# A change to a kernel

A Trainium2 kernel in raw Bass. Each change is traced through the code before it is run; then its result is given, and at the end why.

## The inputs

From the reference program:

~~~python
D_MODEL = 1024
BATCH = 1
SEQ = 256
DEPTH = 2
GDN_HEADS = 8
GDN_DK = 128
GDN_DV = 128
GDN_QK = GDN_HEADS * GDN_DK
GDN_WIDTH = GDN_HEADS * GDN_DV
GDN_CONV_CH = 2 * GDN_QK + GDN_WIDTH
CONV_WIDTH = 5
CHUNK = 64
DIFF_HEADS = 8
DIFF_DH = 64
DIFF_DV = 2 * DIFF_DH
DIFF_QK = DIFF_HEADS * 2 * DIFF_DH
DIFF_WIDTH = DIFF_HEADS * DIFF_DV
Q_BLOCK = 128
ROPE_THETA = 500000.0
ROPE_DIM = DIFF_DH // 4
EPS = 1e-6
_SEG = (GDN_QK, GDN_QK, GDN_WIDTH, 4 * GDN_HEADS, GDN_WIDTH,
        DIFF_QK, DIFF_QK, DIFF_WIDTH, DIFF_WIDTH, D_MODEL, D_MODEL)
N_IN = sum(_SEG)
SPLIT_IDX = tuple(sum(_SEG[:i + 1]) for i in range(len(_SEG) - 1))
DEPTH_2 = 1
MIX_WIDTH = D_MODEL
POOL_WIDTH = MIX_WIDTH // 2
POOL_WINDOWS = (2, 4, 8, 16)
N_POOL_GROUPS = len(POOL_WINDOWS)
POOL_GROUP_DIM = POOL_WIDTH // N_POOL_GROUPS
ATTN_WIDTH = MIX_WIDTH - POOL_WIDTH
HEAD_DIM = 64
N_ATTN_HEADS = ATTN_WIDTH // HEAD_DIM
DILATED_BRANCHES = ((128, 1), (512, 4), (2048, 16))
ATTN_BLOCK = 128
def setup_inputs(seed=0):
    out = dict(first_inputs(seed))
    for name, value in second_inputs(seed + 1).items():
        if name != "x":
            out[name + "_2"] = value
    return out
def setup_inputs(seed=0):
    import zlib
    import numpy as np
    out = dict(_drawn_inputs(seed))
    spreads = {}
    factors = {'diff_subln_w': 3.834,
     'b_router_2': 2.678,
     'b_gate_up_2': 8.0,
     'b_down_2': 8.0,
     'g_ple_2': 7.592}
    for name, (base, spread) in spreads.items():
        noise = np.random.default_rng([zlib.crc32(name.encode()), seed]).standard_normal(out[name].shape)
        drawn = base * np.exp(spread * noise) if base else spread * noise
        out[name] = __import__('jax').numpy.asarray(drawn.astype(out[name].dtype))
    for name, factor in factors.items():
        out[name] = (out[name] * factor).astype(out[name].dtype)
    return out
~~~

## The kernel

This version passes the check below. Parts that the changes do not touch are left out, as marked.

~~~python
import math
from contextlib import ExitStack
import numpy as np
import concourse.bass as bass
from concourse import mybir
F32 = mybir.dt.float32
I32 = mybir.dt.int32
ALU = mybir.AluOpType
ACT = mybir.ActivationFunctionType
AXX = mybir.AxisListType.X
P = 128
S = 256
NT = S // P
D = 1024
KC = D // P
DEPTH = 2
H = 8
PAIRS = 4
NB = 512
CH = 3 * D
CB = CH // P
TAPS = 5
PAD = TAPS // 2
AB = 3 * D
Z_A = AB + 4 * H
Q_B = Z_A + D
Z_B = Q_B + 3 * D
GATES = Z_B + D
LEVELS = 7
EPS = 1e-6
NE = 32
TOPK = 4
CAP = 64
ROUNDS = S // CAP
SLOTS = 6
RING = 5
ROPE_HALF = 8
NEG = -1e30
DIFF_SCALE = 64 ** -0.5
C_ID, C_TRI, C_STRICT, C_IOTA, C_LVL = 0, 128, 384, 512, 640
C_MISC = C_LVL + LEVELS * 2 * P
C_N = C_MISC + 12
V_NORM, V_MIX, V_FFN, V_PLE, V_POOL, V_N = 0, 16, 24, 32, 40, 44
GDN_STEPS = 15
DIFF_STEPS = 6
LAYER_STEPS = 32
MERGE_STEPS = 8
# ... lines 48 to 85 left out
def block_kernel(nc, a, out):
    ctx = ExitStack()
    with ctx:
        def sb(name, shape, dt=F32):
            return ctx.enter_context(nc.sbuf_tensor(name, shape, dt))
        sems = {}
        def s(name):
            if name not in sems:
                sems[name] = ctx.enter_context(nc.semaphore(name))
            return sems[name]
        ONCE = {
# ... lines 97 to 100 left out
        def once(signal):
            return next(s(name) for name, signals in ONCE.items() if signal in signals)
        def await_once(eng, signal):
            for name, signals in ONCE.items():
                if signal in signals:
                    eng.wait_ge(s(name), signals.index(signal) + 1)
        class Steps:
            def __init__(self, eng, name):
                self.eng, self.sem, self.base, self.n = eng, s(name), 0, 0
            def start(self, base):
                self.base, self.n = base, 0
            def do(self, ins):
                self.n += 1
                ins.then_inc(self.sem, 1)
            def fence(self):
                self.eng.wait_ge(self.sem, self.base + self.n)
            def link(self, ins):
                self.do(ins)
                self.fence()
            def ended(self, n):
                assert self.n == n, (self.n, n)
        ds = bass.ds
        def unit_half(ap, u, v, odd):
            c = 1 << v
            e = odd ^ (u // 2)
            return ap[:, u * P:(u + 1) * P].rearrange("p (b e c) -> p b e c", e=2, c=c)[:, :, e, :]
        def half(ap, d, v, odd):
            c = 1 << v
            e = odd ^ d
            return ap[:, 2 * d * P:2 * (d + 1) * P].rearrange("p (b e c) -> p b e c", e=2, c=c)[:, :, e, :]
# ... lines 131 to 133 left out
        c_main = sb("c_main_sb", [P, C_N])
        ident = c_main[:, C_ID:C_ID + P]
# ... lines 136 to 145 left out
        small = sb("small", [P, 64])
        eps, one1, ss, rstd = small[:, 0:1], small[:, 1:2], small[:, 4:6], small[:, 6:8]
# ... lines 148 to 153 left out
        wab = sb("wab", [P, DEPTH * KC * 4 * H])
# ... lines 155 to 160 left out
        R_GDN, R_SUB, R_ALOG, R_DT, R_LAM, R_N = 0, 128, 256, 272, 288, 544
        rows = sb("rows", [P, DEPTH * R_N])
        rounds_i = sb("rounds_i", [P, 1], I32)
        rel = sb("rel", [33, H])
        pos_i = sb("pos_i", [P, NT], I32)
        scratch = nc.dram_tensor("bias_scratch", (H, P, NB), F32).ap()
        region = sb("region", [P, 19552 + KC * NB])
        def view(at, n):
            return region[:, at:at + n]
        qb, kb, vb = (view(n * NT * D, NT * D).rearrange("p (t c) -> p t c", t=NT) for n in range(3))
        XC = S + 2 * PAD
# ... lines 172 to 178 left out
        W0 = 12384
        def wk(n, k=1):
            return view(W0 + int(n * NB), int(k * NB))
        def units(ap):
            return ap.rearrange("p (u c) -> p u c", c=P)
# ... lines 184 to 219 left out
        XT = view(4096, 512).rearrange("p (k c) -> p k c", k=KC)
# ... lines 221 to 226 left out
        def te(at):
            return view(at, NT * NE).rearrange("p (t e) -> p t e", t=NT)
# ... lines 229 to 243 left out
        pb = [ctx.enter_context(nc.psum_tensor(f"bank{n}", [P, NB], F32)) for n in range(8)]
        block = ctx.enter_context(nc.Block())
        LAYER_TILES, seen = [], [0] * SLOTS
        for pos in range(26):
# ... lines 248 to 250 left out
        PER_LAYER = seen
        MIX_SLOTS = (4, 3, 2, 1, 0, 5)
        LOADED = [DEPTH * n + 1 for n in PER_LAYER]
        def slot_mem(slot):
            return ring[:, slot * KC * NB:(slot + 1) * KC * NB] if slot < RING else view(19552, KC * NB)
        def slot_w(slot):
            return slot_mem(slot).rearrange("p (k n) -> p k n", k=KC)
        def tile_src(l, pos):
            if pos < 6:
                c = pos * NB
            elif pos < 12:
                c = Q_B + (pos - 6) * NB
            elif pos < 16:
                c = (Z_A if pos < 14 else Z_B) + (pos % 2) * NB
            elif pos < 24:
                g, kind = divmod(pos - 16, 4)
                if kind % 2:
                    return a["w_pa" if kind == 1 else "w_pb"][l, :, g * NB:(g + 1) * NB]
                c = GATES + kind // 2 * D + g * NB
            else:
                return a["w_out"][l, :, (pos - 24) * NB:(pos - 23) * NB]
            return a["w_in"][l, :, c:c + NB]
        def tile_read(l, pos):
            if pos < 6:
                return "qkv_ps", l * 12 + 2 * (pos + 1)
            if pos < 12:
                return "seg_ps", l * 12 + 2 * (pos - 5)
            if pos < 16:
                return "z_ps", l * 8 + 2 * (pos - 11)
            if pos < 24:
                return "merge_ps1", l * 8 + pos - 15
            return "xo_ps", l * 4 + pos - 21
        lay = "(k p) n -> p k n"
        NCONST = 7 + DEPTH * 7 + 2
        @block.sync
        def _(sp):
            def load(dst, src, name, **kw):
                sp.dma_start(dst, src, **kw).then_inc(s(name), 16)
            load(c_main[:, :], a["c_main"], "const_in")
            load(x[:, :, :], a["x"][0].rearrange("(t p) c -> p t c", p=P), "const_in")
            load(wk(0)[V_NORM:V_MIX, 0:P], a["norm_w"].rearrange("l (k p) -> (l k) p", p=P), "const_in")
            for row, name in ((V_MIX, "g_mix_2"), (V_FFN, "g_ffn_2"), (V_PLE, "g_ple_2")):
                load(wk(0)[row:row + 8, 0:P], a[name].rearrange("l (k p) -> (l k) p", p=P), "const_in")
            load(wk(0)[V_POOL:V_N, 0:P], a["pool_scale_2"].rearrange("l (k p) -> (l k) p", p=P), "const_in")
            for l in range(DEPTH):
                load(wk(0)[0:TAPS * CB, (1 + l) * P:(2 + l) * P], a["conv_w"][l].rearrange("w (b p) -> (w b) p", p=P), "const_in")
                load(wab[:, l * 256:(l + 1) * 256].rearrange("p (k n) -> p k n", k=KC),
                     a["w_in"][l, :, AB:AB + 4 * H].rearrange(lay, p=P), "const_in")
                for off, n, src in ((R_GDN, P, a["gdn_norm_w"][l:l + 1, :]), (R_SUB, P, a["diff_subln_w"][l:l + 1, :]),
                                    (R_ALOG, 16, a["a_log"][l:l + 1].rearrange("o d h -> o (d h)")),
                                    (R_DT, 16, a["dt_bias"][l:l + 1].rearrange("o d h -> o (d h)")),
                                    (R_LAM, 256, a["diff_lambda"][l:l + 1].rearrange("o d h -> o (d h)"))):
                    load(rows[:, l * R_N + off:l * R_N + off + n], src.broadcast_to([P, n]), "const_in")
            load(rel[0:32, :], a["rel_bias_2"], "const_in")
            load(pos_i[:, :], a["positions"][0].rearrange("(t p) -> p t", p=P), "const_in", allow_slow_non_contiguous=True)
            read = {}
            def load_tile(dst, src, slot, reader):
                if slot in read:
                    sp.wait_ge(s(read[slot][0]), read[slot][1])
                load(dst, src, f"w_in_slot{slot}")
                read[slot] = reader
            for l in range(DEPTH):
                for pos in list(range(26)) if l == 0 else [1, 2, 3, 4, 0] + list(range(5, 26)):
                    slot = LAYER_TILES[pos][0]
                    load_tile(slot_w(slot), tile_src(l, pos).rearrange(lay, p=P), slot, tile_read(l, pos))
            sp.wait_ge(s("z_gated"), 8 * DEPTH)
            load(bucket, a["c_bucket"], "bucket_in")
            load(grow_l, a["final_norm_w"].rearrange("(o n) -> o n", o=1).broadcast_to([P, D]), "fnorm_in")
            for n in range(4):
                load_tile(slot_w(MIX_SLOTS[n]), a["w_in_2"][0, :, n * NB:(n + 1) * NB].rearrange(lay, p=P), MIX_SLOTS[n],
                          ("z2_ps", 2 * (n + 1)))
            read[5] = ("x_added", 4 * DEPTH)
            for n in range(2):
                load_tile(slot_w(MIX_SLOTS[4 + n]), a["w_out_2"][0, :, n * NB:(n + 1) * NB].rearrange(lay, p=P),
                          MIX_SLOTS[4 + n], ("xm_ps", n + 3))
            sp.wait_ge(s("x_added"), 4 * DEPTH)
# ... lines 327 to 333 left out
            for t in range(NT):
                src = bass.AP(scratch.tensor, 255 - t * P, [[NB - 1, P], [P * NB, H], [1, S]])
                load(bias2.rearrange("p (h t k) -> p h t k", h=H, t=NT)[:, :, t, :], src, "mix_in")
            def expert(e, i, slots=range(6)):
                for j in slots:
                    if i is None and j in read:
                        sp.wait_ge(s(read[j][0]), read[j][1])
                    if j < 4:
                        src = gate_up_src[ds(e * D + j * 256, 256), :]
                        dst = slot_mem(j).rearrange("p (k n) -> p k n", k=2)
                    else:
# ... lines 345 to 383 left out
        def _(pe):
            def w_wait(l, pos):
                slot, k = LAYER_TILES[pos]
                pe.wait_ge(s(f"w_in_slot{slot}"), 16 * (l * PER_LAYER[slot] + k + 1))
                return slot_w(slot)
            def transpose16(src, n):
                for kp in range(4):
                    for kk in range(2):
                        for t in range(NT):
                            last = pe.transpose(pb[kp][:, (2 * kk + t) * P:(2 * kk + t + 1) * P], src(t, 2 * kp + kk), ident)
                    last.then_inc(s("tr_ps"), 1)
                pe.wait_ge(s("tr_act"), 2 * (n + 1))
                pe.wait_ge(s("tr_dve"), 2 * (n + 1))
            def product(dst, lhs, w, n_k=KC):
                for k in range(n_k):
                    mm = pe.matmul(dst, lhs(k), w(k), start=(k == 0), stop=(k == n_k - 1))
                return mm
            def blk(ap):
                return lambda t, k: ap[:, t, k * P:(k + 1) * P]
            pe.wait_ge(s("const_in"), 16 * NCONST)
            await_once(pe, "ones_set")
            pe.transpose(pb[0][:, 0:V_N], wk(0)[0:V_N, 0:P], ident[0:V_N, 0:V_N])
            for l in range(DEPTH):
                last = pe.transpose(pb[1][:, l * P:l * P + TAPS * CB], wk(0)[0:TAPS * CB, (1 + l) * P:(2 + l) * P],
                                    ident[0:TAPS * CB, 0:TAPS * CB])
            last.then_inc(once("vec_ps"), 1)
            await_once(pe, "vec_sb")
            with pe.Fori(0, DEPTH) as l:
                pe.wait_ge(s("normed"), 2 * (l + 1))
                transpose16(blk(kb), 4 * l)
                for u in range(12):
                    if u % 2 == 0:
                        w = w_wait(l, u // 2)
                    if u >= 4:
                        pe.wait_ge(s("qkv_sb_act" if u % 2 == 0 else "qkv_sb_dve"), l * 6 + (u - 4) // 2 + 1)
                    for b in range(2):
                        c = (2 * (u % 2) + b) * P
                        mm = product(pb[u % 4][:, b * S:(b + 1) * S], lambda k: w[:, k, c:c + P], lambda k: hT[:, k, :])
                    mm.then_inc(s("qkv_ps"), 1)
                for t in range(NT):
                    mm = product(pb[6][:, t * 32:(t + 1) * 32], lambda k: hT[:, k, t * P:(t + 1) * P],
                                 lambda k: wab[:, ds(l * 256 + k * 32, 32)])
                mm.then_inc(s("ab_ps"), 1)
                def decay_rows(n):
                    pe.wait_ge(s("gd_gb"), 2 * n + 1)
                    for u in range(4):
                        mm = pe.matmul(pb[7][:, u * P:(u + 1) * P], gb[:, u, :], tri[:, u // 2, :], start=True, stop=True)
                    mm.then_inc(s("gd_rows_ps"), 1)
                def beta_rows(n):
                    pe.wait_ge(s("gd_gb"), 2 * n + 2)
                    pe.wait_ge(s("gd_diff"), n + 1)
                    for u in range(4):
                        mm = pe.matmul(pb[7][:, u * P:(u + 1) * P], bb[:, u, :], ident, start=True, stop=True)
                    mm.then_inc(s("gd_brow_ps"), 1)
                def norms(n):
                    pe.wait_ge(s("gd_sq"), n + 1)
                    pe.wait_ge(s("gd_bm"), n + 1)
                    pe.matmul(pb[7][:, :], ones[:, :], e3[:, 0:2 * S], start=True, stop=True).then_inc(s("gd_norm_ps"), 1)
                def kv_rows(n):
                    pe.wait_ge(s("gd_qkn"), 2 * (n + 1))
                    for t in range(NT):
                        pe.transpose(pb[7][:, t * P:(t + 1) * P], kTh[:, t * P:(t + 1) * P], ident)
                        mm = pe.transpose(pb[7][:, (2 + t) * P:(3 + t) * P], vTh[:, t * P:(t + 1) * P], ident)
                    mm.then_inc(s("gd_kv_ps"), 1)
                def gram(n, par):
                    pe.wait_ge(s("gd_kv"), n + 1)
                    for t in range(NT):
                        kt = kTh[:, t * P:(t + 1) * P]
                        pe.matmul(pb[7][:, t * P:(t + 1) * P], kt, kt, start=True, stop=True)
                        mm = pe.matmul(pb[7][:, (2 + t) * P:(3 + t) * P], kt, q2[par][:, t * P:(t + 1) * P], start=True, stop=True)
                    mm.then_inc(s("gd_kk_ps"), 1)
# ... lines 455 to 484 left out
                def z_part(j, t, parts):
                    for k in parts:
                        mm = pe.matmul(pb[3][:, :], hT[:, k, t * P:(t + 1) * P], ring[:, ds(j * (-KC * NB) + (3 * KC + k) * NB, NB)],
                                       start=(k == 0), stop=(k == KC - 1))
                    if parts[-1] == KC - 1:
                        mm.then_inc(s("z_ps"), 1)
                Z_PARTS = {3: [0, 1], 4: [2], 5: [3], 6: [4]}
                def scores(n):
                    pe.wait_ge(s("at_qkT"), n + 1)
                    for m in range(2):
                        for t in range(NT):
                            mm = pe.matmul(pb[5 + m][:, t * S:(t + 1) * S], qkTh[m * 64:(m + 1) * 64, t * P:(t + 1) * P],
                                           qkTh[m * 64:(m + 1) * 64, S:2 * S], start=True, stop=True)
                        mm.then_inc(s("at_s_ps"), 1)
# ... lines 499 to 698 left out
            def gather():
                for k in range(KC):
                    for t in range(NT):
                        mm = pe.matmul(pb[3][:, k * CAP:(k + 1) * CAP], h2[:, t, k * P:(k + 1) * P], P1[:, t, :],
                                       start=(t == 0), stop=(t == 1))
                mm.then_inc(s("gather_ps"), 1)
            def combine():
                for hf in range(2):
                    for t in range(NT):
                        mm = pe.matmul(pb[4 + 2 * t + hf][:, :], CT[hf * 64:(hf + 1) * 64, t, :], ysb[hf * 64:(hf + 1) * 64, :],
                                       start=False, stop=False, skip_group_check=True)
                mm.then_inc(s("combined"), 1)
# ... lines 711 to 776 left out
        def _(act):
            me = Steps(act, "act_steps")
            in_layer = Steps(act, "act_layer_steps")
            in_gdn = Steps(act, "act_prep_steps")
            in_head = Steps(act, "act_head_steps")
            def copies16(n, scale):
                for j, kp in enumerate((0, 2)):
                    act.wait_ge(s("tr_ps"), 4 * n + kp + 1)
                    for kk in range(2):
                        k = 2 * kp + kk
                        dst, sc = scale(k)
                        last = act.activation(dst, pb[kp][:, kk * S:(kk + 1) * S], ACT.Copy, scale=sc)
                    last.then_inc(s("tr_act"), 1)
            def row_rstd(steps, junk, added=None):
                for t in range(NT):
                    if added:
                        act.wait_ge(s(added), 2 * (t + 1))
                    steps.do(act.activation(junk[:, t, :], x[:, t, :], ACT.Square, accum_out=ss[:, t:t + 1]))
                steps.fence()
                ss_rstd(steps)
            def ss_rstd(steps):
                steps.link(act.activation(rstd, ss, ACT.Ln, bias=eps, scale=1.0 / D))
                act.activation(rstd, rstd, ACT.Exp, scale=-0.5).then_inc(s("rstd"), 1)
            def hT_with(at):
                return lambda k: (hT[:, k, :], vec[:, at(k)])
            await_once(act, "angles")
            act.activation(cosb[:, :, :], cosb[:, :, :], ACT.Sin)
            act.activation(sinb[:, :, :], sinb[:, :, :], ACT.Sin).then_inc(once("sincos"), 1)
            await_once(act, "vec_ps")
            act.activation(vec[:, :], pb[0][:, 0:V_N], ACT.Copy)
            act.activation(conv_wT[:, 0:TAPS * CB], pb[1][:, 0:TAPS * CB], ACT.Copy)
            act.activation(conv_wT[:, TAPS * CB:2 * TAPS * CB], pb[1][:, P:P + TAPS * CB], ACT.Copy).then_inc(once("vec_sb"), 1)
            await_once(act, "lam_sums")
            act.activation(lam_s, lam_s, ACT.Exp).then_inc(once("lam_exp"), 1)
            await_once(act, "vec_sb")
            act.preload_act_table_set("natural_log_exp_and_others")
            def square_sum(t):
                in_layer.do(act.activation(kb[:, t, :], x[:, t, :], ACT.Square, accum_out=ss[:, t:t + 1]))
            in_layer.start(0)
            for t in range(NT):
                square_sum(t)
            with act.Fori(0, DEPTH) as l:
                in_layer.start(NT + l * 6)
                in_layer.fence()
                ss_rstd(in_layer)
                copies16(4 * l, lambda k: (hT[:, k, :], vec[:, ds(l * KC + V_NORM + k, 1)]))
                for u in range(0, 12, 2):
                    act.wait_ge(s("qkv_ps"), l * 12 + u + 1)
                    act.activation(conv_b[:, 2 * u:2 * u + 2, PAD:PAD + S], pb[u % 4][:, :].rearrange("p (b c) -> p b c", b=2),
                                   ACT.Copy).then_inc(s("qkv_sb_act"), 1)
# ... lines 827 to 833 left out
                in_layer.do(act.activation(ab[:, 0:2], ab[:, 0:2], ACT.Exp, scale=-1.0))
                act.activation(ea[:, :, :], rows[:, ds(l * R_N + R_ALOG, 16)].rearrange("p (d h) -> p d h", d=2), ACT.Exp).then_inc(s("ab_exp"), 1)
                def silu_exps(n):
                    act.wait_ge(s("gd_conv"), n + 1)
                    in_gdn.link(act.activation(e3, e3, ACT.Exp, scale=-1.0))
                    in_gdn.do(act.activation(e3, e3, ACT.Ln, bias=one1))
                def silu_last_exp():
                    in_gdn.fence()
                    act.activation(e3, e3, ACT.Exp, scale=-1.0).then_inc(s("gd_e"), 1)
                def decay_exp(n, par):
                    act.wait_ge(s("gd_diff"), n + 1)
                    act.activation(Es[par], Es[par], ACT.Exp).then_inc(s("gd_ex"), 1)
                def squares(n):
                    act.wait_ge(s("gd_silu"), n + 1)
                    act.activation(e3[:, 0:2 * S], c3[:, 0:2 * S], ACT.Square).then_inc(s("gd_sq"), 1)
                def inverse_norms(n):
                    act.wait_ge(s("gd_norm_ps"), n + 1)
                    in_gdn.link(act.activation(e3[:, 0:2 * S], pb[7][:, :], ACT.Ln, bias=eps))
                    act.activation(e3[:, 0:2 * S], e3[:, 0:2 * S], ACT.Exp, scale=-0.5).then_inc(s("gd_rn"), 1)
                def kv_copy(n):
                    act.wait_ge(s("gd_kv_ps"), n + 1)
                    act.activation(kv, units(pb[7][:, :]), ACT.Copy).then_inc(s("gd_kv"), 1)
                def first_copies(n):
                    act.wait_ge(s("gd_v_ps"), n * LEVELS + 1)
                    act.activation(T, units(pb[0][:, :]), ACT.Copy).then_inc(s("gd_vcopy"), 1)
                    act.wait_ge(s("at_qkT_ps"), n + 1)
                    act.activation(qkTh, pb[4][:, :], ACT.Copy).then_inc(s("at_qkT"), 1)
                def level_copy(n, v):
                    act.wait_ge(s("gd_v_ps"), n * LEVELS + v + 1)
                    act.activation(V, units(pb[0][:, :]), ACT.Copy).then_inc(s("gd_vcopy"), 1)
# ... lines 864 to 974 left out
            def bias_copies(hs):
                for h in hs:
                    act.wait_ge(s("bias_ps"), h + 1)
                    act.activation(view(h * NB, NB), pb[4 + h % 4][:, :], ACT.Copy).then_inc(s("bias_rows"), 1)
# ... lines 979 to 998 left out
            def pair_qk(i):
                act.wait_ge(s("at_qkT_ps"), DEPTH * H + i + 1)
                if i > 0:
                    act.wait_ge(s("at_s_ps"), 2 * (DEPTH * H + i))
                act.activation(qkT2, pb[0][:, :], ACT.Copy).then_inc(s("at_qkT"), 1)
# ... lines 1004 to 1030 left out
            act.wait_ge(s("gather_ps"), 1)
            act.activation(XT, pb[3][:, :].rearrange("p (k c) -> p k c", k=KC), ACT.Copy).then_inc(s("XT_sb"), 1)
            act.wait_ge(s("rounds_known"), 1)
            rounds = act.value_load(rounds_i[0:1, 0:1], min_val=1, max_val=ROUNDS)
            n_items = act.snap(rounds * NE)
            with act.Fori(0, n_items) as i:
                act.wait_ge(s("g_clamped"), i + 1)
                act.activation(sg, gm, ACT.Sigmoid, scale=1.702).then_inc(s("sig"), 1)
                act.wait_ge(s("gather_ps"), i + 2)
                act.activation(XT, pb[3][:, :].rearrange("p (k c) -> p k c", k=KC), ACT.Copy).then_inc(s("XT_sb"), 1)
                act.wait_ge(s("y_ps"), i + 1)
                act.activation(ysb, pb[2][:, :], ACT.Copy).then_inc(s("y_sb"), 1)
# ... lines 1043 to 1047 left out
            def last_rstd(t):
                act.wait_ge(s("x_ple"), 2 * (t + 1))
                me.link(act.activation(xn3[:, t, :], x[:, t, :], ACT.Square, accum_out=ss[:, t:t + 1]))
                me.link(act.activation(rstd[:, t:t + 1], ss[:, t:t + 1], ACT.Ln, bias=eps, scale=1.0 / D))
                act.activation(rstd[:, t:t + 1], rstd[:, t:t + 1], ACT.Exp, scale=-0.5).then_inc(s("rstd"), 1)
# ... lines 1053 to 1061 left out
        def _(dve):
            me = Steps(dve, "dve_steps")
# ... lines 1064 to 1068 left out
            def copies16(n, scale):
                for kp in (1, 3):
                    dve.wait_ge(s("tr_ps"), 4 * n + kp + 1)
                    for kk in range(2):
                        dst, sc = scale(2 * kp + kk)
                        src = pb[kp][:, kk * S:(kk + 1) * S]
                        last = dve.tensor_copy(dst, src) if sc is None else dve.tensor_scalar(dst, src, sc, None, ALU.mult)
                    last.then_inc(s("tr_dve"), 1)
            def normed(dst, n, row=None):
                dve.wait_ge(s("rstd"), n + 1)
                for t in range(NT):
                    if row is None:
                        ins = dve.tensor_scalar(dst[:, t, :], x[:, t, :], rstd[:, t:t + 1], None, ALU.mult)
                    else:
                        ins = dve.scalar_tensor_tensor(dst[:, t, :], x[:, t, :], rstd[:, t:t + 1], row, ALU.mult, ALU.mult)
                    ins.then_inc(s("normed"), 1)
            me.do(dve.memset(small[:, :], EPS))
            me.do(dve.memset(ones[:, :], 1.0))
            me.do(dve.memset(rel[32:33, :], 1.0))
            me.fence()
            me.link(dve.memset(one1, 1.0))
            dve.wait_ge(s("const_in"), 16 * NCONST)
            me.link(dve.tensor_copy(cosb[:, :, 0:1], pos_i[:, :].unsqueeze(2)))
            dve.tensor_scalar(ones[:, 0:1], ones[:, 0:1], 1.0, None, ALU.mult).then_inc(once("ones_set"), 1)
            ang, turn = wk(5)[:, 0:16].rearrange("p (t c) -> p t c", t=NT), wk(5)[:, 16:32].rearrange("p (t c) -> p t c", t=NT)
            me.link(dve.tensor_tensor(ang, cosb[:, :, 0:1].broadcast_to([P, NT, ROPE_HALF]),
                                      inv_freq.unsqueeze(1).broadcast_to([P, NT, ROPE_HALF]), ALU.mult))
            MAGIC = 1.5 * 2.0 ** 23
            TWO_PI = (6.28125, 0.00193500518798828125, 2 * math.pi - 6.28125 - 0.00193500518798828125)
            for dst, quarter in ((sinb, 0.0), (cosb, 0.25)):
                me.link(dve.tensor_scalar(turn, ang, 1.0 / (2 * math.pi), quarter, ALU.mult, ALU.add))
                me.link(dve.tensor_scalar(turn, turn, MAGIC, None, ALU.add))
                me.link(dve.tensor_scalar(turn, turn, MAGIC, None, ALU.subtract))
                me.link(dve.scalar_tensor_tensor(dst[:, :, :], turn, -TWO_PI[0], ang, ALU.mult, ALU.add))
                me.link(dve.scalar_tensor_tensor(dst[:, :, :], turn, -TWO_PI[1], dst[:, :, :], ALU.mult, ALU.add))
                me.link(dve.scalar_tensor_tensor(dst[:, :, :], turn, -TWO_PI[2], dst[:, :, :], ALU.mult, ALU.add))
                if quarter:
                    me.link(dve.tensor_scalar(dst[:, :, :], dst[:, :, :], math.pi / 2, None, ALU.add))
                me.link(dve.tensor_scalar(dst[:, :, :], dst[:, :, :], 3.141592, -3.141592, ALU.min, ALU.max))
            dve.tensor_scalar(sinb[:, :, :], sinb[:, :, :], 1.0, None, ALU.mult).then_inc(once("angles"), 1)
            lam_p = wk(6)
            for l in range(DEPTH):
                lp = rows[:, l * R_N + R_LAM:l * R_N + R_LAM + 256].rearrange("p (a b c) -> p a b c", a=2, b=2)
                me.link(dve.tensor_tensor(lam_p[:, 0:128].rearrange("p (a c) -> p a c", a=2), lp[:, :, 0, :], lp[:, :, 1, :], ALU.mult))
                me.link(dve.tensor_reduce(lam_s[:, 2 * l:2 * l + 2], lam_p[:, 0:128].rearrange("p (a c) -> p a c", a=2), AXX, ALU.add))
                sub = rows[:, l * R_N + R_SUB:l * R_N + R_SUB + P]
                me.link(dve.tensor_scalar(sub, sub, one_lam[:, l:l + 1], None, ALU.mult))
            dve.tensor_scalar(lam_s, lam_s, 1.0, None, ALU.mult).then_inc(once("lam_sums"), 1)
            await_once(dve, "lam_exp")
            lam2 = lam_s.rearrange("p (l a) -> p l a", a=2)
# ... lines 1119 to 1124 left out
            with dve.Fori(0, DEPTH) as l:
                in_layer.start(l * (LAYER_STEPS + MERGE_STEPS))
                normed(kb, l)
                copies16(4 * l, lambda k: (hT[:, k, :], vec[:, ds(l * KC + V_NORM + k, 1)]))
                in_layer.do(dve.memset(conv_b[:, 0:H, 0:PAD], 0.0))
                in_layer.do(dve.memset(conv_b[:, 0:H, PAD + S:XC], 0.0))
# ... lines 1131 to 1145 left out
                in_layer.link(dve.tensor_scalar(ab_t[:, 0], ab_t[:, 0], -1.0, None, ALU.mult))
                dve.tensor_tensor(z, ab_t[:, 0], ea[:, :, :].unsqueeze(2).broadcast_to([P, 2, NT, H]), ALU.mult).then_inc(s("g_sb"), 1)
                def rotate(t4):
                    v4 = t4.rearrange("p t (g c) -> p t g c", g=16)
# ... lines 1150 to 1162 left out
                def conv_taps(h, js):
                    for j in js:
                        for m in range(3):
                            src = conv_in[:, ds(h * XC + (m * H * XC + j), S)]
                            w = conv_wT[:, ds(l * (TAPS * CB) + h + (j * CB + m * H), 1)]
                            dst = c3[:, m * S:(m + 1) * S]
                            if j == 0:
                                in_gdn.do(dve.tensor_scalar(dst, src, w, None, ALU.mult))
                            else:
                                in_gdn.do(dve.scalar_tensor_tensor(dst, src, w, dst, ALU.mult, ALU.add))
                        in_gdn.fence()
                def conv_end(n):
                    dve.tensor_scalar(e3, c3, -40.0, None, ALU.max).then_inc(s("gd_conv"), 1)
                def decay_diff(h, n, par):
                    dve.wait_ge(s("gd_rows_ps"), n + 1)
                    for u in range(4):
                        ins = dve.tensor_scalar(Es[par][:, u, :], pb[7][:, u * P:(u + 1) * P], gcum[:, ds(h + u * H, 1)], 0.0,
                                                ALU.subtract, ALU.min)
                    ins.then_inc(s("gd_diff"), 1)
                def beta_decay(n, par):
                    dve.wait_ge(s("gd_em"), n + 1)
                    dve.wait_ge(s("gd_brow_ps"), n + 1)
                    dve.tensor_tensor(LTs[par], Es[par], units(pb[7][:, :]), ALU.mult).then_inc(s("gd_bm"), 1)
                def silu_end(n):
                    dve.wait_ge(s("gd_e"), n + 1)
                    dve.tensor_tensor(c3, c3, e3, ALU.mult).then_inc(s("gd_silu"), 1)
                def unit_qk(n, par):
                    dve.wait_ge(s("gd_rn"), n + 1)
                    dve.scalar_tensor_tensor(q2[par], c3[:, 0:S], P ** -0.5, e3[:, 0:S], ALU.mult, ALU.mult).then_inc(s("gd_qkn"), 1)
                    dve.tensor_tensor(kTh, kTh, e3[:, S:2 * S], ALU.mult).then_inc(s("gd_qkn"), 1)
                def gram_decay(n, par):
                    kk4 = pb[7][:, :].rearrange("p (s t c) -> p s t c", s=2, t=NT)
                    dve.wait_ge(s("gd_kk_ps"), n + 1)
                    L4 = LTs[par].rearrange("p (d t) c -> p d t c", d=2)
                    dve.tensor_tensor(L4, L4, kk4[:, 0:1].broadcast_to([P, 2, NT, P]), ALU.mult).then_inc(s("gd_lt"), 1)
                    E4 = Es[par].rearrange("p (d t) c -> p d t c", d=2)
                    dve.tensor_tensor(E4, E4, kk4[:, 1:2].broadcast_to([P, 2, NT, P]), ALU.mult)
                ab_f = ab[:, :, :, :].rearrange("p c t h -> p (c t h)")
                def beta_kv(h, n):
                    dve.wait_ge(s("gd_kv"), n + 1)
                    dve.tensor_tensor(vbeta.rearrange("p (d t) c -> p d t c", d=2),
                                      kv.rearrange("p (s t) c -> p s t c", s=2)[:, 1:2].broadcast_to([P, 2, NT, P]),
                                      bb.rearrange("p (d t) c -> p d t c", d=2), ALU.mult).then_inc(s("gd_vb"), 1)
                    for d in range(2):
                        dve.tensor_scalar(kbg[:, d, :], kv[:, 1 - d, :], ab_f[:, ds(h + (1 + d) * H, 1)],
                                          eg[:, ds(h + (1 + d) * H, 1)], ALU.mult, ALU.mult).then_inc(s("gd_vb"), 1)
                def k_end(h):
                    for d in range(2):
                        dve.tensor_scalar(kend[:, d, :], kv[:, d, :], gend[:, ds(h + 3 * d * H, 1)], None, ALU.mult).then_inc(s("gd_vb"), 1)
                def first_level(n):
                    dve.wait_ge(s("gd_lvl"), n * LEVELS + 1)
                    dve.tensor_tensor(U, ident.unsqueeze(1).broadcast_to([P, 4, P]), Lv[0], ALU.subtract).then_inc(s("gd_u"), 1)
                def level(n, v):
                    if v < LEVELS - 1:
                        dve.wait_ge(s("gd_tv_ps"), n * (LEVELS - 2) + v)
                        for d in range(2):
                            ins = dve.tensor_tensor(half(T_f, d, v, 0), half(T_f, d, v, 0), half(pb[1], d, v, 0), ALU.subtract)
                        ins.then_inc(s("gd_t"), 1)
                    dve.wait_ge(s("gd_vu_ps"), n * (LEVELS - 1) + v)
                    for d in range(2):
                        ins = dve.tensor_tensor(half(U_f, d, v, 1), half(U_f, d, v, 1), half(pb[2], d, v, 1), ALU.subtract)
                    ins.then_inc(s("gd_u"), 1)
                def gate(us, n):
                    dve.wait_ge(s("gd_y"), n)
                    dve.wait_ge(s("z_sb"), n)
                    dve.wait_ge(s("at_y"), n)
                    for u in us:
                        g, t = u // 2 % 2, u % 2
                        if u < 4:
                            y = ya[:, 4 * g:4 * g + 4, t, :].rearrange("p (s a) c -> p s a c", s=2)
                        else:
                            y = qb[:, t, g * NB:(g + 1) * NB].rearrange("p (s a c) -> p s a c", s=2, a=2)
                        dve.tensor_tensor(y, y, sz[:, u], ALU.mult).then_inc(s("z_gated"), 1)
# ... lines 1236 to 1383 left out
            def pair_bias(i):
                n, p = DEPTH * H + i, p2[i % 2]
                if i >= 2:
                    dve.wait_ge(s("at_pT_ps"), n - 1)
                for m in range(2):
                    dve.wait_ge(s("at_s_ps"), 2 * n + m + 1)
                    in_dil.do(dve.scalar_tensor_tensor(p[:, m * NB:(m + 1) * NB], pb[1 + m][:, :], 0.125,
                                                       bias2[:, (2 * i + m) * NB:(2 * i + m + 1) * NB], ALU.mult, ALU.add))
                in_dil.fence()
                in_dil.link(dve.tensor_reduce(mx, p.rearrange("p (j k) -> p j k", j=4), AXX, ALU.max))
                dve.tensor_scalar(nmx, mx, -1.0, None, ALU.mult).then_inc(s("at_max"), 1)
# ... lines 1395 to 1420 left out
            dve.wait_ge(s("bpad_zero"), 2)
            dve.memset(e0[0:1, :], 1.0).then_inc(s("bpad_zero"), 1)
            dve.wait_ge(s("x_mixed"), 4)
            dve.wait_ge(s("g_ffn_in"), 16)
            normed(h2, 4, grow)
            copies16(9, lambda k: (hT[:, k, :], None))
            dve.memset(CT, 0.0)
            dve.wait_ge(s("normed"), 2 * DEPTH + 6)
            dve.memset(ysb, 0.0).then_inc(s("y_sb"), 1)
            dve.wait_ge(s("ffn_in"), 16 * 3)
            r2 = Steps(dve, "dve_router_steps")
            await_once(dve, "logits_ps")
            r2.link(dve.tensor_tensor(logits, pb[0][:, 0:2 * NE].rearrange("p (t e) -> p t e", t=NT),
                                      brow.unsqueeze(1).broadcast_to([P, NT, NE]), ALU.add))
            for t in range(NT):
                r2.do(dve.max(top8[:, t, :], logits[:, t, :]))
            r2.fence()
            dve.tensor_scalar(rt[:, 0:2].unsqueeze(2), top8[:, :, 0:1], -1.0, None, ALU.mult).then_inc(once("top_neg"), 1)
            for t in range(NT):
# ... lines 1440 to 1443 left out
            r2.link(dve.tensor_scalar(rt[:, 4:6], rt[:, 2:4], -1.0, float(TOPK), ALU.mult, ALU.add))
            src, dst = m_eq, pre0
            for sh in (1, 2, 4, 8, 16):
                r2.do(dve.tensor_copy(dst[:, :, 0:sh], src[:, :, 0:sh]))
                r2.link(dve.tensor_tensor(dst[:, :, sh:NE], src[:, :, sh:NE], src[:, :, 0:NE - sh], ALU.add))
                src, dst = dst, (pre1 if dst is pre0 else pre0)
            for t in range(NT):
                r2.do(dve.scalar_tensor_tensor(msk[:, t, :], src[:, t, :], rt[:, 4 + t:5 + t], m_eq[:, t, :], ALU.is_le, ALU.mult))
            r2.fence()
            dve.tensor_tensor(msk, msk, m_gt, ALU.add).then_inc(once("mask_sb"), 1)
# ... lines 1454 to 1478 left out
            NX = (ROUNDS + 1) * NE
# ... lines 1480 to 1508 left out
            def gate_low(u):
                dve.wait_ge(s("ple_ps"), 2 * u + 1)
                dve.tensor_scalar(pl[u], pb[u // 2 + 2 * (u % 2)][:, :], -40.0, None, ALU.max).then_inc(s("ple_low"), 1)
            def last_norm(t):
                dve.wait_ge(s("x_ple"), 2 * (t + 1))
                dve.wait_ge(s("rstd"), 7 + t)
                dve.scalar_tensor_tensor(x[:, t, :], x[:, t, :], rstd[:, t:t + 1], grow_l, ALU.mult, ALU.mult).then_inc(s("y_final"), 1)
# ... lines 1516 to 1522 left out
                dve.wait_ge(s("ple_ps"), 2 * u + 2)
                r3.link(dve.tensor_tensor(pl[u], pl[u], pb[4 + t + 2 * g][:, :], ALU.mult))
                xs = x[:, t, g * NB:(g + 1) * NB]
                dve.tensor_tensor(xs, xs, pl[u], ALU.add).then_inc(s("x_ple"), 1)
                if u == 2:
                    last_norm(0)
            last_norm(1)
        @block.gpsimd
        def _(pool):
            with pool.Fori(0, DEPTH) as l:
                def rows_of(h):
                    ab_u = ab[:, :, :, :].rearrange("p c t h -> p (c t) h")
                    pool.tensor_tensor(gb, ab_u[:, 4:8, ds(h, 1)].broadcast_to([P, 4, P]), ones[:, :].unsqueeze(1).broadcast_to([P, 4, P]),
                                       ALU.mult).then_inc(s("gd_gb"), 1)
                    pool.tensor_copy(bb, ab_u[:, 0:4, ds(h, 1)].broadcast_to([P, 4, P])).then_inc(s("gd_gb"), 1)
                def within(n, par):
                    pool.wait_ge(s("gd_ex"), n + 1)
                    E4 = Es[par].rearrange("p (d t) c -> p d t c", d=2)
                    pool.tensor_tensor(E4, E4, tri.unsqueeze(2).broadcast_to([P, 2, NT, P]), ALU.mult).then_inc(s("gd_em"), 1)
                def attention_qk(h):
                    pool.tensor_tensor(qk_h[:, 0:2, :], qb[:, :, ds(h * P, P)], ones[:, :].unsqueeze(1).broadcast_to([P, NT, P]),
                                       ALU.mult).then_inc(s("at_qk"), 1)
                    pool.tensor_copy(qk_h[:, 2:4, :], kb[:, :, ds(h * P, P)]).then_inc(s("at_qk"), 1)
                def head_step(h, par, n, prep=True):
                    pool.wait_ge(s("gd_lt"), n + 1)
                    for v in range(LEVELS):
                        if v == 1:
                            pool.wait_ge(s("gd_u"), n * LEVELS + 1)
                        elif v > 2:
                            pool.wait_ge(s("gd_v_ps"), n * LEVELS + v - 1)
                        pool.tensor_tensor(Lv[v % 2].rearrange("p (d t) c -> p d t c", d=2),
                                           LTs[par].rearrange("p (d t) c -> p d t c", d=2),
                                           lvl[:, v].unsqueeze(2).broadcast_to([P, 2, NT, P]), ALU.mult).then_inc(s("gd_lvl"), 1)
                        if prep:
                            if v == 1:
                                rows_of(h + 1)
                            elif v == 4:
                                within(n + 1, 1 - par)
                                pool.wait_ge(s("at_qkT_ps"), n + 1)
                                attention_qk(h + 1)
                pool.wait_ge(s("gcum_sb"), l + 1)
                rows_of(0)
                within(l * H, 0)
                pool.wait_ge(s("roped"), 2 * (l + 1))
                attention_qk(0)
                with pool.Fori(0, H // 2 - 1) as j:
                    for par in range(2):
                        head_step(2 * j + par, par, l * H + 2 * j + par)
                for par in range(2):
                    head_step(H - 2 + par, par, l * H + H - 2 + par, prep=(par == 0))
                pool.wait_ge(s("at_y"), (l + 1) * H)
_INS = ["x", "positions", "norm_w", "w_in", "conv_w", "a_log", "dt_bias", "gdn_norm_w", "diff_lambda", "diff_subln_w",
        "w_pa", "w_pb", "w_out", "final_norm_w", "p_2", "g_mix_2", "w_in_2", "w_pool_2", "pool_scale_2", "rel_bias_2",
        "w_out_2", "g_ffn_2", "w_router_2", "b_router_2", "w_gate_up_2", "b_gate_up_2", "w_down_2", "b_down_2",
        "g_ple_2", "w_ple_gate_2", "w_ple_proj_2", "g_final_2"]
def kernel(**inputs):
    import concourse.bacc as bacc
    from concourse.bass_utils import run_bass_kernel_spmd
    nc = bacc.Bacc("TRN2", target_bir_lowering=False, num_devices=1)
    arrays = {name: np.ascontiguousarray(inputs[name]) for name in _INS}
    arrays.update(shape_constants())
    aps = {name: nc.dram_tensor(name + "_dram", v.shape, mybir.dt.from_np(v.dtype), kind="ExternalInput").ap()
           for name, v in arrays.items()}
    out = nc.dram_tensor("out_dram", (1, S, D), F32, kind="ExternalOutput").ap()
    block_kernel(nc, aps, out)
    r = run_bass_kernel_spmd(nc, [{name + "_dram": v for name, v in arrays.items()}], core_ids=[0])
    return np.asarray(r.results[0]["out_dram"])
~~~

## The check

Each version is built for the chip and then run in the instruction-level simulator with its race detector on. The run must end, and the outputs must be finite and agree with the reference within bounds. A version can fail by a data race, a semaphore race, a deadlock, NaN or inf, wrong values, a read of memory that it has not written, or a refusal by the build. The simulator fills memory that was never written with NaN and refuses most reads of bytes that still belong to an earlier tile.

## Change 1, to the kernel above

~~~diff
--- before.py
+++ after.py
@@ -281,28 +281,26 @@
                 return "merge_ps1", l * 8 + pos - 15
             return "xo_ps", l * 4 + pos - 21
         lay = "(k p) n -> p k n"
-        NCONST = 7 + DEPTH * 7 + 2
+        NCONST = 6 + DEPTH * 6
+        NLATER = DEPTH + 2
         @block.sync
         def _(sp):
             def load(dst, src, name, **kw):
                 sp.dma_start(dst, src, **kw).then_inc(s(name), 16)
-            load(c_main[:, :], a["c_main"], "const_in")
-            load(x[:, :, :], a["x"][0].rearrange("(t p) c -> p t c", p=P), "const_in")
+            load(pos_i[:, :], a["positions"][0].rearrange("(t p) -> p t", p=P), "angles_in", allow_slow_non_contiguous=True)
+            load(c_main[:, C_MISC:C_N], a["c_main"][:, C_MISC:C_N], "angles_in")
+            load(x[:, :, :], a["x"][0].rearrange("(t p) c -> p t c", p=P), "x_in")
+            load(ident, a["c_main"][:, C_ID:C_ID + P], "const_in")
             load(wk(0)[V_NORM:V_MIX, 0:P], a["norm_w"].rearrange("l (k p) -> (l k) p", p=P), "const_in")
             for row, name in ((V_MIX, "g_mix_2"), (V_FFN, "g_ffn_2"), (V_PLE, "g_ple_2")):
                 load(wk(0)[row:row + 8, 0:P], a[name].rearrange("l (k p) -> (l k) p", p=P), "const_in")
             load(wk(0)[V_POOL:V_N, 0:P], a["pool_scale_2"].rearrange("l (k p) -> (l k) p", p=P), "const_in")
-            for l in range(DEPTH):
-                load(wk(0)[0:TAPS * CB, (1 + l) * P:(2 + l) * P], a["conv_w"][l].rearrange("w (b p) -> (w b) p", p=P), "const_in")
-                load(wab[:, l * 256:(l + 1) * 256].rearrange("p (k n) -> p k n", k=KC),
-                     a["w_in"][l, :, AB:AB + 4 * H].rearrange(lay, p=P), "const_in")
-                for off, n, src in ((R_GDN, P, a["gdn_norm_w"][l:l + 1, :]), (R_SUB, P, a["diff_subln_w"][l:l + 1, :]),
-                                    (R_ALOG, 16, a["a_log"][l:l + 1].rearrange("o d h -> o (d h)")),
-                                    (R_DT, 16, a["dt_bias"][l:l + 1].rearrange("o d h -> o (d h)")),
-                                    (R_LAM, 256, a["diff_lambda"][l:l + 1].rearrange("o d h -> o (d h)"))):
-                    load(rows[:, l * R_N + off:l * R_N + off + n], src.broadcast_to([P, n]), "const_in")
-            load(rel[0:32, :], a["rel_bias_2"], "const_in")
-            load(pos_i[:, :], a["positions"][0].rearrange("(t p) -> p t", p=P), "const_in", allow_slow_non_contiguous=True)
+            def load_later():
+                for l in range(DEPTH):
+                    load(wab[:, l * 256:(l + 1) * 256].rearrange("p (k n) -> p k n", k=KC),
+                         a["w_in"][l, :, AB:AB + 4 * H].rearrange(lay, p=P), "later_in")
+                load(rel[0:32, :], a["rel_bias_2"], "later_in")
+                load(c_main[:, P:C_MISC], a["c_main"][:, P:C_MISC], "later_in")
             read = {}
             def load_tile(dst, src, slot, reader):
                 if slot in read:
@@ -313,6 +311,8 @@
                 for pos in list(range(26)) if l == 0 else [1, 2, 3, 4, 0] + list(range(5, 26)):
                     slot = LAYER_TILES[pos][0]
                     load_tile(slot_w(slot), tile_src(l, pos).rearrange(lay, p=P), slot, tile_read(l, pos))
+                    if l == 0 and pos == 1:
+                        load_later()
             sp.wait_ge(s("z_gated"), 8 * DEPTH)
             load(bucket, a["c_bucket"], "bucket_in")
             load(grow_l, a["final_norm_w"].rearrange("(o n) -> o n", o=1).broadcast_to([P, D]), "fnorm_in")
@@ -420,6 +420,7 @@
                         c = (2 * (u % 2) + b) * P
                         mm = product(pb[u % 4][:, b * S:(b + 1) * S], lambda k: w[:, k, c:c + P], lambda k: hT[:, k, :])
                     mm.then_inc(s("qkv_ps"), 1)
+                pe.wait_ge(s("later_in"), 16 * NLATER)
                 for t in range(NT):
                     mm = product(pb[6][:, t * 32:(t + 1) * 32], lambda k: hT[:, k, t * P:(t + 1) * P],
                                  lambda k: wab[:, ds(l * 256 + k * 32, 32)])
@@ -799,9 +800,25 @@
                 act.activation(rstd, rstd, ACT.Exp, scale=-0.5).then_inc(s("rstd"), 1)
             def hT_with(at):
                 return lambda k: (hT[:, k, :], vec[:, at(k)])
+            def load(dst, src):
+                act.dma_start(dst, src).then_inc(s("const_in"), 16)
+            for l in range(DEPTH):
+                load(wk(0)[0:TAPS * CB, (1 + l) * P:(2 + l) * P], a["conv_w"][l].rearrange("w (b p) -> (w b) p", p=P))
+                for off, n, src in ((R_GDN, P, a["gdn_norm_w"][l:l + 1, :]), (R_SUB, P, a["diff_subln_w"][l:l + 1, :]),
+                                    (R_ALOG, 16, a["a_log"][l:l + 1].rearrange("o d h -> o (d h)")),
+                                    (R_DT, 16, a["dt_bias"][l:l + 1].rearrange("o d h -> o (d h)")),
+                                    (R_LAM, 256, a["diff_lambda"][l:l + 1].rearrange("o d h -> o (d h)"))):
+                    load(rows[:, l * R_N + off:l * R_N + off + n], src.broadcast_to([P, n]))
+            def square_sum(t):
+                in_layer.do(act.activation(kb[:, t, :], x[:, t, :], ACT.Square, accum_out=ss[:, t:t + 1]))
+            act.wait_ge(s("x_in"), 16)
+            in_layer.start(0)
+            for t in range(NT):
+                square_sum(t)
             await_once(act, "angles")
             act.activation(cosb[:, :, :], cosb[:, :, :], ACT.Sin)
             act.activation(sinb[:, :, :], sinb[:, :, :], ACT.Sin).then_inc(once("sincos"), 1)
+            act.preload_act_table_set("natural_log_exp_and_others")
             await_once(act, "vec_ps")
             act.activation(vec[:, :], pb[0][:, 0:V_N], ACT.Copy)
             act.activation(conv_wT[:, 0:TAPS * CB], pb[1][:, 0:TAPS * CB], ACT.Copy)
@@ -809,12 +826,6 @@
             await_once(act, "lam_sums")
             act.activation(lam_s, lam_s, ACT.Exp).then_inc(once("lam_exp"), 1)
             await_once(act, "vec_sb")
-            act.preload_act_table_set("natural_log_exp_and_others")
-            def square_sum(t):
-                in_layer.do(act.activation(kb[:, t, :], x[:, t, :], ACT.Square, accum_out=ss[:, t:t + 1]))
-            in_layer.start(0)
-            for t in range(NT):
-                square_sum(t)
             with act.Fori(0, DEPTH) as l:
                 in_layer.start(NT + l * 6)
                 in_layer.fence()
@@ -1087,7 +1098,7 @@
             me.do(dve.memset(rel[32:33, :], 1.0))
             me.fence()
             me.link(dve.memset(one1, 1.0))
-            dve.wait_ge(s("const_in"), 16 * NCONST)
+            dve.wait_ge(s("angles_in"), 16 * 2)
             me.link(dve.tensor_copy(cosb[:, :, 0:1], pos_i[:, :].unsqueeze(2)))
             dve.tensor_scalar(ones[:, 0:1], ones[:, 0:1], 1.0, None, ALU.mult).then_inc(once("ones_set"), 1)
             ang, turn = wk(5)[:, 0:16].rearrange("p (t c) -> p t c", t=NT), wk(5)[:, 16:32].rearrange("p (t c) -> p t c", t=NT)
@@ -1106,6 +1117,7 @@
                     me.link(dve.tensor_scalar(dst[:, :, :], dst[:, :, :], math.pi / 2, None, ALU.add))
                 me.link(dve.tensor_scalar(dst[:, :, :], dst[:, :, :], 3.141592, -3.141592, ALU.min, ALU.max))
             dve.tensor_scalar(sinb[:, :, :], sinb[:, :, :], 1.0, None, ALU.mult).then_inc(once("angles"), 1)
+            dve.wait_ge(s("const_in"), 16 * NCONST)
             lam_p = wk(6)
             for l in range(DEPTH):
                 lp = rows[:, l * R_N + R_LAM:l * R_N + R_LAM + 256].rearrange("p (a b c) -> p a b c", a=2, b=2)
@@ -1427,6 +1439,7 @@
             dve.memset(CT, 0.0)
             dve.wait_ge(s("normed"), 2 * DEPTH + 6)
             dve.memset(ysb, 0.0).then_inc(s("y_sb"), 1)
+            dve.wait_ge(s("later_in"), 16 * NLATER)
             dve.wait_ge(s("ffn_in"), 16 * 3)
             r2 = Steps(dve, "dve_router_steps")
             await_once(dve, "logits_ps")
@@ -1529,6 +1542,7 @@
             last_norm(1)
         @block.gpsimd
         def _(pool):
+            pool.wait_ge(s("later_in"), 16 * NLATER)
             with pool.Fori(0, DEPTH) as l:
                 def rows_of(h):
                     ab_u = ab[:, :, :, :].rearrange("p c t h -> p (c t) h")
~~~

### Trace

1. The diff, hunk by hunk.
- Constants: `NCONST` becomes 6 + DEPTH * 6 and `NLATER = DEPTH + 2` appears.
- Sync loads: `pos_i` and `c_main[:, C_MISC:C_N]` count on `angles_in`, `x` on `x_in`, `ident` and the norm rows on `const_in`. `load_later` sends `wab`, `rel[0:32]` and `c_main[:, P:C_MISC]` on `later_in`.
- Tile loop: `load_later()` is called after tile pos 1 of layer 0.
- PE: wait on `later_in` before the `wab` products into bank 6.
- ACT: issues the `conv_w` and `rows` DMAs on `const_in`. The `square_sum` pair (writes `kb`, `ss`) moves ahead of `await_once(act, "angles")`, behind a wait on `x_in`. The table preload moves up.
- DVE: the early wait becomes `angles_in` at 32, the `const_in` wait moves after `angles`, and a `later_in` wait is added before the router.
- Pool: wait on `later_in` at the start.

2. Do the counts agree? `const_in`: Sync issues `ident` 1, `norm_w` 1, the three gains 3 and `pool_scale_2` 1, making 6. ACT issues 2 × (1 + 5) = 12. The total is 18, and NCONST = 6 + 12 = 18, so the waited value is 288. `later_in`: 2 `wab` + `rel` + `c_main` = 4 = NLATER, value 64. `angles_in`: two loads, value 32. `x_in`: one load, value 16. Every wait asks for the complete total of its semaphore, so the partial counts that the Trainium skill warns about in "DMA: Bandwidth & Descriptors" cannot satisfy one early, though two queues feed `const_in`.

3. Does `c_main` arrive whole? C_MISC = 640 + 7 × 2 × 128 = 2432 and C_N = 2444. The pieces are [0, 128), [128, 2432) and [2432, 2444): no gap and no overlap. DVE reads `inv_freq` after `angles_in` and `one_lam` after `const_in`. Their view definitions are left out; 12 misc columns have room for 8 frequencies and the lambda constants. Nothing printed contradicts their being there.

4. Can the late part be read too soon? PE reaches `wab` and then `tri` in `decay_rows` after its `later_in` wait. Pool reads `tri` and `lvl` after its opening wait. DVE in the router follows its new wait. `rel` is used for the bias far later, after PE has waited. DVE's `memset(rel[32:33, :], 1.0)` touches partition 32 and the DMA touches 0 to 31, so those writes are disjoint. Some reader bodies are left out; the printed ones are covered.

5. Can the Sync queue stall ahead of `load_later`? At l = 0 pos 0 and pos 1 are the first loads of their slots, and `if slot in read` guards the wait. If both fell in one slot, the wait would be for PE's `qkv_ps` of pos 0, which needs nothing from `later_in`, since PE waits for that only after all 12 units. Those 12 units do need tiles 2 to 5, which Sync issues after `load_later`; its DMAs themselves wait on nothing. No cycle appears.

6. Are the ACT-issued loads ordered with their readers? PE waits `const_in` at 288 before transposing `wk(0)`; DVE waits for it before `rows`. ACT reads `rows[... R_ALOG ...]` inside the layer loop, after `vec_sb` and so after `vec_ps`, which PE raised behind its `const_in` wait. SBUF to HBM copying without a cast is legal on the ACT queue. The `wk(0)` columns are 0:128 for norms and 128:384 for `conv_w`, disjoint.

7. Is `x` ready for DVE? `normed(kb, l)` waits on `rstd`, which ACT raises after waiting `x_in`. That chain covers the `x` reads. `normed` also overwrites `kb` after ACT's junk squares, through the same `rstd`, with `in_layer.fence()` before it.

8. Does moving the squares disturb `kb`? `kb` is region 2048 to 4096. The preamble's staging starts at W0 = 12384: `wk(5)` at 14944 and `wk(6)` at 15456. Slot 5 starts at 19552. None overlaps `kb`.

9. Who else writes `ss`? `ss` is `small[:, 4:6]`. The moved code is:
`act.wait_ge(s("x_in"), 16)`, then `act.activation(kb[:, t, :], x[:, t, :], ACT.Square, accum_out=ss[:, t:t + 1])`.
For t = 0 it writes column 4, for t = 1 column 5. DVE's preamble has `me.do(dve.memset(small[:, :], EPS))`, which writes all 64 columns, 4 and 5 included. Which edge orders the two? In the earlier version ACT first did `await_once(act, "angles")`, and DVE raised that after `me.fence()`, so the memset was ordered before the squares. Now the squares precede that wait in ACT's program. The only semaphore ACT waits on before them is `x_in`.

10. Could `x_in` carry the DVE ordering indirectly? It is raised by a Sync DMA of `x`. Ahead of that DMA Sync has only the `pos_i` and misc loads, with no wait on DVE or on `dve_steps`. ACT's own preceding instructions are DMA starts with no waits. DVE's `me.fence()` makes DVE wait for its own `dve_steps`; ACT never waits on that. The Trainium skill's architecture overview says engines run in parallel and synchronise only through semaphores. So the memset and the two accumulator writes are unordered on every schedule: if the memset came late, `ss` would hold 1e-6 and the first `rstd` would be wrong. In time the memset will almost surely finish before `x` lands, so values would survive, but the missing edge is what a race detector looks for.

11. Other uses of `small` by ACT, such as `eps` in `ss_rstd` and `one1`, come after the `angles` wait, so they stay ordered. The table move is harmless: both Sins precede the preload, and the functions between its new place and its old one are Copy and Exp.

12. Weighing. Counts, piecewise constants, queue progress and the late readers hold. One fault is certain: DVE's memset of `small` against ACT's `accum_out=ss[...]`, two writes to columns 4 and 5 with no path between them. It is met at the start of the run, ahead of any output. The forecast is a data race; the remaining doubt is whether the detector judges by ordering or by overlap in time.

Verdict before the run: it fails with a data race (chance of passing: 8 in 100).

### Result

The version failed with a data race.

~~~text
RaceCondition: Single-core race (core 0)
WRITE(small) without proper synchronization with prior op WRITE(small) which is DVE instruction #1, but this WRITE is only synchronized with DVE instructions through #0.
Prior Instruction I-3441 : DVE Memset out=[dt.float32@small_set:[[64, 128], [1, 64]]] mode=Const constant=897988541  update:S[dve_steps]++1
Current Instruction I-2542 : ACT Activation wait:S[x_in]>=16 out=[dt.float32@region_set+2048:[[23648, 128], [1, 1024]], dt.float32@small_set+4:[[64, 128], [1, 1]]] in=[dt.float32@x_set:[[2048, 128], [1, 1024]], 0, 1, 0] func=ActivationFunctionType.Square  update:S[act_layer_steps]++1
~~~

## Trying a fix

Step 9 of the trace found this. I-3441, DVE instruction #1, is the memset of `small`, 64 columns. I-2542 is ACT's Square for t = 0, writing `ss` at column 4 behind only `x_in` >= 16. ACT needs a wait that covers the memset.

~~~diff
--- before.py
+++ after.py
@@ -812,4 +812,5 @@
             def square_sum(t):
                 in_layer.do(act.activation(kb[:, t, :], x[:, t, :], ACT.Square, accum_out=ss[:, t:t + 1]))
+            act.wait_ge(s("dve_steps"), 3)
             act.wait_ge(s("x_in"), 16)
             in_layer.start(0)
~~~

A count of 3 takes in the memsets of `small`, `ones` and `rel`, so both squares follow the first. A count of 1 would leave the next two increments unordered; the fourth is issued behind `me.fence()` at 3, so it is safe. Those memsets wait on nothing, so no cycle arises. The remaining risk is an early reader or writer in left-out lines, hidden by this first stop. A pass is likely. Chance of passing: 86 in 100.

The patched version passed the check.

The run confirms that the wait orders the squares behind the memset of `small` and that the check finds no second fault; the patched version was not run on a chip. The patch cures the fault. It also makes ACT wait for the `ones` and `rel` memsets, which the fault does not require, and keeps the squares ahead of the `angles` wait. The try was wrong that a count of 1 would leave the next two increments unordered. They come from the same engine as the first, in program order, so they are ordered after the increment that the wait counts. `decay_rows` waits in this way on `gd_gb` at `2 * n + 1`, between two Pool increments with no wait between them. A count of 1 was not run here. Moving them back behind that wait would also serve, but gives up that part of the change.

## Why change 1 failed

The governing rule is in the Trainium skill's architecture overview: engines run in parallel and synchronise only through semaphores, and unsynced access to the same memory is a real hazard. Before the change the squares stood after the waits for `angles`, `vec_ps`, `lam_sums` and `vec_sb`, which all lie behind the memset. On a chip a late memset would leave EPS in `ss` and spoil the first `rstd`. The memset probably ends before `x` lands, so actual damage is unclear.

The trace in hindsight. The forecast was right. Step 9 decided it by pairing the whole-tile memset with the moved accumulator write, and step 10 ruled out an indirect order through `x_in`. Step 6 has false words: it says "SBUF to HBM copying", but the ACT loads go from DRAM inputs into `wk(0)` and `rows`; their legality is unchanged. Steps 3 and 4 rested partly on left-out view definitions and readers, and the patched version's pass shows no fault there under the check. The failing run also settles the doubt in step 12: the detector reported the missing order.

To carry over. When an instruction is moved ahead of a cross-engine wait, list every operand it reads or writes, `accum_out` included, and check that the remaining waits order it against every conflicting access of those bytes by another engine, a whole-tile initialising memset included.
